# A change to a kernel

A Trainium2 kernel in raw Bass for eight cores. Each change is traced through the code before it is run; then its result is given, and at the end why.

## The inputs

From the reference program:

~~~python
D_MODEL = 2048
BATCH = 4
SEQ = 2048
DEPTH = 1
GRID_W = 64
CTX_LEN = 256
HEAD_DIM = 128
N_Q_HEADS = 12
N_KV_HEADS = 4
Q_PER_KV = N_Q_HEADS // N_KV_HEADS
N_FOURIER_GROUPS = 4
FOURIER_GROUP_DIM = 128
ATTN_WIDTH = N_Q_HEADS * HEAD_DIM
KV_WIDTH = N_KV_HEADS * HEAD_DIM
FOURIER_WIDTH = N_FOURIER_GROUPS * FOURIER_GROUP_DIM
IN_WIDTH = ATTN_WIDTH + 2 * KV_WIDTH + FOURIER_WIDTH
MIX_WIDTH = ATTN_WIDTH + FOURIER_WIDTH
D_FF = 4 * D_MODEL
Q_BLOCK = 128
ROPE_THETA = 10000.0
ROPE_AXIS_DIM = HEAD_DIM // 2
N_MOD = 6
EPS = 1e-6
kernel_name = "hybrid_gqa_fourier_dit_prefix_layer"
def setup_inputs(seed: int = 0) -> dict:
    key = jax.random.key(seed)
    ks = jax.random.split(key, 16)
    f32 = jnp.float32
    n = lambda k, shape, s: jax.random.normal(k, shape, f32) * s
    return {
        "x": n(ks[0], (BATCH, SEQ, D_MODEL), 1.0),
        "c": n(ks[1], (BATCH, D_MODEL), 1.0),
        "ctx": n(ks[2], (BATCH, CTX_LEN, D_MODEL), 1.0),
        "c_ctx": n(ks[3], (D_MODEL,), 1.0),
        "w_ada": n(ks[4], (DEPTH, D_MODEL, N_MOD * D_MODEL), D_MODEL ** -0.5),
        "b_ada": n(ks[5], (DEPTH, N_MOD * D_MODEL), 0.02),
        "norm1_g": 1.0 + n(ks[6], (DEPTH, D_MODEL), 0.02),
        "w_in": n(ks[7], (DEPTH, D_MODEL, IN_WIDTH), D_MODEL ** -0.5),
        "q_norm_g": 1.0 + n(ks[8], (DEPTH, HEAD_DIM), 0.02),
        "k_norm_g": 1.0 + n(ks[9], (DEPTH, HEAD_DIM), 0.02),
        "w_fourier": n(ks[10], (DEPTH, N_FOURIER_GROUPS, FOURIER_GROUP_DIM, FOURIER_GROUP_DIM), FOURIER_GROUP_DIM ** -0.5),
        "w_out": n(ks[11], (DEPTH, MIX_WIDTH, D_MODEL), MIX_WIDTH ** -0.5),
        "norm2_g": 1.0 + n(ks[12], (DEPTH, D_MODEL), 0.02),
        "w_mlp1": n(ks[13], (DEPTH, D_MODEL, D_FF), D_MODEL ** -0.5),
        "w_mlp2": n(ks[14], (DEPTH, D_FF, D_MODEL), D_FF ** -0.5),
        "final_norm_g": 1.0 + n(ks[15], (D_MODEL,), 0.02),
    }
~~~

## The kernel

This version passes the check below. Parts that the changes do not touch are left out, as marked.

~~~python
import heapq
from itertools import chain
import numpy as np
from contextlib import ExitStack
import concourse.bass as bass
import concourse.mybir as mybir
from concourse.bass_utils import run_bass_kernel_spmd
F32 = mybir.dt.float32
BF16 = mybir.dt.bfloat16
ALU = mybir.AluOpType
AF = mybir.ActivationFunctionType
AX = mybir.AxisListType
D = 2048
SEQ = 2048
BATCH = 4
NOWN = 1024
NQH = 12
NKV = 4
EPS = 1e-6
KB = 1024
ENGS = ('pe', 'act', 'dve', 'pool', 'sp')
LAT = {'pe': 0.16, 'act': 0.1, 'dve': 0.108, 'pool': 0.15, 'sp': 0.075}
TAIL = {'pe': 0.164, 'act': 0.12, 'dve': 0.09, 'pool': 0.15, 'sp': 0.0}
DMA_START = 4.5
DMA_RATE = 340e3
DMA_LAT = 2.0
PASSES = 8
class Rec:
    def __init__(self, nc):
        self.nc = nc
        self.ops = []
        self.base = {}
        self.dma_cnt = {}
        self.level = 0.0
        self.lag = 0
    def buf(self, name, off, shape, dt=F32):
        n = int(np.prod(shape))
        t = self.nc.alloc_sbuf_tensor_at(name, [128, n], dt, offset=self.sb0 + off)
        a = t[:, :]
        self.base[a.tensor.name] = ('S', off)
        if len(shape) == 2:
            a = a.rearrange("p (a b) -> p a b", a=shape[0])
        elif len(shape) == 3:
            a = a.rearrange("p (a b c) -> p a b c", a=shape[0], b=shape[1])
        return a
    def spans(self, ap):
# ... lines 47 to 65 left out
        return out
    def add(self, eng, fn, reads=(), writes=(), dur=0.1, dma=None, nbytes=0, level=None, after=(), far=((), ())):
        r = [x for a in reads for x in self.spans(a)] + [('D', i, i + 1) for i in far[0]]
        w = [x for a in writes for x in self.spans(a)] + [('D', i, i + 1) for i in far[1]]
        i = len(self.ops)
        if dma is not None:
            self.dma_cnt[dma] = self.dma_cnt.get(dma, 0) + 16
            ev = ('d', dma, self.dma_cnt[dma])
        else:
            ev = ('c', eng, i)
        self.ops.append(dict(i=i, eng=eng, fn=fn, r=r, w=w, dur=dur, dma=dma, nbytes=nbytes, ev=ev, after=after,
                             prio=(self.level if level is None else level, i + self.lag)))
        return i
    @staticmethod
    def fs(ap):
        n = 1
        for s in ap.shape[1:]:
            n *= s
        return n
    def mms(self, items, level=None, more=False):
        dur = 0.0
        for o, l, r, a, b in items:
# ... lines 88 to 96 left out
        def fn(e):
            for o, l, r, a, b in items:
                ins = e.matmul(o, lhsT=l, rhs=r, start=a, stop=b, skip_group_check=more)
            return ins
        self.add('pe', fn, [x for it in items for x in (it[1], it[2])], [it[0] for it in items], dur, level=level)
    def acc(self, out, pairs, step=4, level=None):
        n = len(pairs)
        for k in range(0, n, step):
            self.mms([(out, l, r, q == 0, q == n - 1) for q, (l, r) in list(enumerate(pairs))[k:k + step]], level)
    def trs(self, items, ident, level=None):
        def fn(e):
            for o, i_ in items:
                ins = e.transpose(out=o, in_=i_, identity=ident)
            return ins
        self.add('pe', fn, [it[1] for it in items] + [ident], [it[0] for it in items], 0.055 * len(items), level=level)
# ... lines 112 to 127 left out
    def tt(self, out, a, b, op, eng='dve', level=None):
        n = self.fs(out)
        if eng == 'dve':
            half = not self.inps(a, b) and all(x.dtype == BF16 for x in (out, a, b))
            dur = (n / (2 if half else 1) + 80 + 58 * self.inps(a, b)) / 960.
        else:
            dur = 0.25 + n * 1.85e-3
        self.add(eng, lambda e: e.tensor_tensor(out=out, in0=a, in1=b, op=op), [a, b], [out], dur, level=level)
    def stt(self, out, a, s, b, op0, op1, level=None):
        self.add('dve', lambda e: e.scalar_tensor_tensor(out=out, in0=a, scalar=s, in1=b, op0=op0, op1=op1),
                 [a, b] + ([] if isinstance(s, float) else [s]), [out], (self.fs(out) + 64 + 58 * self.inps(a, b)) / 960., level=level)
    def ts(self, out, a, s1, s2, op0, op1=None, level=None):
        kw = {} if op1 is None else dict(op1=op1)
        self.add('dve', lambda e: e.tensor_scalar(out=out, in0=a, scalar1=s1, scalar2=s2, op0=op0, **kw),
                 [a] + [s for s in (s1, s2) if s is not None and not isinstance(s, float)], [out],
                 (self.fs(out) / (1 if self.inps(a) else 2) + 64) / 960., level=level)
    def copy(self, out, in_, eng='dve', level=None):
        if eng == 'act':
            self.add('act', lambda e: e.copy(out=out, in_=in_), [in_], [out], 0.051 + self.fs(in_) / 1.2e3, level=level)
        else:
            self.add('dve', lambda e: e.tensor_copy(out=out, in_=in_), [in_], [out], (self.fs(out) + 50) / 960., level=level)
    def inps(self, *aps):
        return any(self.base[a.tensor.name][0] == 'P' for a in aps)
    def memset(self, out, v, eng='dve', level=None):
        self.add(eng, lambda e: e.memset(out, v), [], [out], 0.1, level=level)
    def dma(self, q, out, in_, key, load=True, level=None, after=(), far=((), ())):
        nb = 4 * 128 * (self.fs(out) if load else self.fs(in_))
        return self.add(q, lambda e: e.dma_start(out=out, in_=in_), [] if load else [in_], [out] if load else [],
                        0.55 if q == 'pool' else 0.45, dma=key, nbytes=nb, level=level, after=after, far=far)
# ... lines 157 to 162 left out
        index = {s: {c: k for k, c in enumerate(sorted(cuts[s]))} for s in cuts}
# ... lines 164 to 230 left out
    def list_schedule(self, took):
# ... lines 232 to 251 left out
        while len(order) < len(ops):
            best = None
            for e in ENGS:
# ... lines 255 to 258 left out
                else:
                    continue
                if best is None or t < best[0]:
                    best = (t, e)
            t, e = best
            while pend[e] and pend[e][0][0] <= t:
                _, p, i = heapq.heappop(pend[e])
                heapq.heappush(avail[e], (p, i))
# ... lines 267 to 270 left out
            done = free[e] + TAIL[e]
            if op['dma'] is not None:
                issued[e].append((free[e], i))
                done = free[e] + took[i]
            op['t1'] = done
            order.append(op)
            for q in succ[i]:
                if i not in ops[q]['pre']:
                    est[q] = max(est[q], free[e])
                else:
                    same = ops[q]['eng'] == e and op['dma'] is None
                    to = ops[q]['eng']
                    est[q] = max(est[q], free[e] if same and e == 'pe' else done + (0.1 if same else LAT[to]))
                npred[q] -= 1
                if npred[q] == 0:
                    heapq.heappush(pend[ops[q]['eng']], (est[q], ops[q]['prio'], q))
        return order, issued
    def plan(self):
# ... lines 289 to 296 left out
        for op in self.order:
# ... lines 298 to 301 left out
            for q, hard in op['pre'].items():
                o = self.ops[q]
                if o['dma'] is not None:
                    evs.append((0, o['ev'][1], o['ev'][2], q))
                elif o['eng'] == eng == 'pe':
                    continue
                else:
                    evs.append((1, o['eng'], pos[q], q))
            for kind, a, b, q in sorted(evs, key=lambda x: (x[0], x[1], -x[2])):
                k = ('d', a) if kind == 0 else ('c', a)
                if kn.get(k, -1) >= b:
                    continue
                waits.append((kind, a, b, q))
                kn[k] = b
                if kind == 1:
                    signal.add(q)
                for k2, v in snap[q].items():
                    if kn.get(k2, -1) < v:
                        kn[k2] = v
            op['waits'] = waits
# ... lines 322 to 328 left out
    def emit(self, stack):
# ... lines 330 to 333 left out
        esem = {e: stack.enter_context(nc.semaphore('s_' + e)) for e in ENGS}
        dsem = {k: stack.enter_context(nc.semaphore('d_' + str(k))) for k in self.dma_cnt}
        per = {e: [o for o in self.order if o['eng'] == e] for e in ENGS}
        def run(name, eng):
            for op in per[name]:
# ... lines 339 to 343 left out
                ins = op['fn'](eng)
                if op['dma'] is not None:
                    ins.then_inc(dsem[op['dma']], 16)
                elif op['i'] in self.sig:
                    ins.then_inc(esem[name], 1)
            if name == 'sp':
                for k, v in self.dma_cnt.items():
                    if k.startswith('out'):
                        eng.wait_ge(dsem[k], v)
        with nc.Block() as block:
            @block.tensor
            def _(e):
                run('pe', e)
            @block.scalar
            def _(e):
                run('act', e)
            @block.vector
            def _(e):
                run('dve', e)
            @block.gpsimd
            def _(e):
                run('pool', e)
            @block.sync
            def _(e):
                run('sp', e)
ORDER = [8, 14, 10, 12, 9, 15, 11, 13, 0, 6, 2, 4, 1, 7, 3, 5, 16, 17]
KSEQ = [4, 5, 8, 7, 9, 6, 10, 0, 11, 1, 12, 2, 13, 3, 14, 15, 16, 17]
KORDER = [ORDER[n] for n in KSEQ if n < 16]
NPAIR = 32
GROUPS = [10, 9, 9, 4]
KH = max(GROUPS)
QUADS = (3, 0, 1, 2)
DORDER = [(0, 1, 2, 3, 4, 5, 6, 7), (7, 6, 1, 0, 3, 2, 5, 4), (0, 1, 2, 3, 4, 5, 6, 7)]
STAY = (6, 7)
BETWEEN = {(0, 0): 0, (1, 0): 1, (1, 4): 2, (2, 0): 3}
PARTS = [(0, 0, 512), (1, 0, 256), (1, 256, 384), (1, 384, 512)]
LAST = [[(12, 4, 'pool', 1), (0, 4, 'dve', 2), (4, 4, 'dve', 2), (8, 4, 'dve', 2)],
        [(12, 4, 'pool', 1), (0, 4, 'dve', 2), (4, 4, 'dve', 2), (8, 4, 'dve', 2)],
        [(12, 4, 'pool', 2), (0, 4, 'dve', 4), (4, 4, 'dve', 4), (8, 4, 'dve', 4)],
        [(12, 4, 'pool', 2), (0, 4, 'dve', 4), (4, 4, 'dve', 4), (8, 4, 'dve', 4)]]
CB = {}
CF = {}
def _slots():
    o = 0
    for n, w in (('ident', 128), ('ones', 128), ('selb', 384), ('dft2', 16), ('rr2', 8)):
        CB[n] = (o, w)
        o += w
    CB['_'] = (o, 0)
    o = 0
    for n, w in (('g1', 16), ('g2', 16), ('fg', 16), ('bada', 96), ('c', 32), ('qg', 256), ('kg', 256), ('dmask', 1), ('sgn', 1)):
        CF[n] = (o, w)
        o += w
    CF['_'] = (o, 0)
_slots()
def build_program():
    nc = bass.Bass("TRN2", target_bir_lowering=False)
    R = Rec(nc)
    def din(name, shape, dt=F32):
        return nc.dram_tensor(name, list(shape), dt, kind="ExternalInput").ap()
# ... lines 403 to 409 left out
    w1_d = din("w1", [NPAIR * 128, 4 * 1024])
    w2_d = din("w2", [(len(GROUPS) - 1) * 8 * 128, 4 * KH * 128])
    w2l_d = din("w2l", [128, 16 * 1024])
    wf_d = din("w_f", [128, 512])
# ... lines 414 to 422 left out
    mid_d = nc.dram_tensor("mid", [32 * 128, 512], F32, kind="Internal").ap()
    out_d = nc.dram_tensor("out", [2 * 16 * 128, 512], F32, kind="ExternalOutput").ap()
    with ExitStack() as st:
        slab_bytes = 207 * KB + 768
        st.enter_context(nc.sbuf_tensor("slab", [128, slab_bytes // 4], F32))
        R.sb0 = nc.sbuf_base - slab_bytes
        psum = [st.enter_context(nc.psum_tensor("ps_%d" % b, [128, 512], F32)) for b in range(8)]
        PS = [p[:, :] for p in psum]
        for b in range(8):
            R.base[PS[b].tensor.name] = ('P', b * 2048)
        PSB = [p[:, :].bitcast(BF16) for p in psum]
        o = [0]
        def small(name, shape, dt=F32):
            n = int(np.prod(shape)) * (2 if dt == BF16 else 4)
            b = R.buf(name, o[0], shape, dt)
            o[0] += -(-n // 32) * 32
            return b
# ... lines 440 to 449 left out
        BV = small('bv', [512])
# ... lines 451 to 453 left out
        IDF, RHO = [R.buf(n_, o[0] + 512 * i, [128]) for i, n_ in enumerate(('identf', 'rho'))]
        SQA = small('sqa', [512])
        o_sqa = o[0] - 2 * KB
        assert o[0] <= 11.5 * KB, o[0]
        def cbv(n):
            return cb[:, CB[n][0]:CB[n][0] + CB[n][1]]
        def cfv(n):
            return cf[:, CF[n][0]:CF[n][0] + CF[n][1]]
# ... lines 462 to 465 left out
        qg2, kg2 = cfv('qg'), cfv('kg')
        def at(name, kb, shape, dt=F32):
            return R.buf(name, int((kb - 0.5 if kb < 144 else kb) * KB), shape, dt)
        H = [at('h_%d' % i, 12 + 4 * i, [16, 128], BF16) for i in range(8)]
        WU = at('wu', 60, [16, 512], BF16)
        WV = at('wv', 76, [16, 512], BF16)
        WK = at('wk', 92, [16, 512], BF16)
        WQ = [at('wq_0', 60, [16, 512], BF16), at('wq_1', 44, [16, 512], BF16)]
        Ue = at('ue', 44, [4, 512], BF16)
        Uo = at('uo', 48, [4, 512], BF16)
        HF = [at('hf_%d' % i, 52 + 4 * i, [16, 128], BF16) for i in range(2)]
        qT = [at('qT_%d' % i, kb, [4, 1024], BF16) for i, kb in enumerate((76, 92, 100))]
        mixF = at('mixF', 84, [4, 1024], BF16)
        kT = at('kT', 108, [4, 2304], BF16)
        V = at('v', 126, [18, 4, 130], BF16)
        AD0 = [at('wada_%d' % i, 108 + 8 * i, [16, 256], BF16) for i in range(4)]
        ADM = [at('wadm', 160, [16, 256], BF16)]
        AD1 = [at('wadb_%d' % i, 144 + 8 * i, [16, 256], BF16) for i in range(3)]
        XS = [at('xs_%d' % i, kb, [16, 128]) for i, kb in enumerate((144, 152, 160, 192, 176, 184))]
        XI = [4, 1, 5, 2, 0, 3, 0, 1, 2, 3, 0, 1, 2, 3, 0, 1, 1, 0]
        SQ = [at('sqx_%d' % i, kb, [16, 128], BF16) for i, kb in enumerate((168, 200))]
        Y = [at('y_%d' % i, 176 + 2 * i, [512]) for i in range(4)]
        YL = Y + [at('yl_%d' % i, kb, [512]) for i, kb in enumerate((186, 190, 172, 174))]
        YK = [at('yk_%d' % i, kb, [512]) for i, kb in enumerate((168, 170, 174))]
        T1 = [at('t1_%d' % i, 184 + 2 * i, [512]) for i in range(2)]
        T2 = [at('t2_%d' % i, 188 + 2 * i, [512]) for i in range(2)]
        XB = [at('xb_%d' % i, 192 + i, [512], BF16) for i in range(2)]
        BR = [at('br_%d' % i, 192 + i, [512], BF16) for i in range(2)]
        BRQ = [at('brq_%d' % i, 84 + i, [512], BF16) for i in range(2)]
        BK, BKC, BVD = [at(n, 194 + 2 * i, [512]) for i, n in enumerate(('bk', 'bkc', 'bvd'))]
        BQ = [R.buf('bq_0', o_sqa, [512]), at('bq_1', 196, [512])]
        ROP = [at('rope_%d' % i, 200 + i, [2, 128]) for i in range(2)]
        RQ = [at('ropeq_%d' % i, 198 + 6 * i, [4, 128]) for i in range(2)]
        ROG = [at('ropeg_%d' % i, 202 + i, [256]) for i in range(2)]
        UA = at('ua', 204, [512])
        CT = at('dftc', 144, [4, 512], BF16)
        ST = at('dfts', 148, [4, 512], BF16)
        AB = [at('ab_%d' % i, 156 + i, [512], BF16) for i in range(4)]
        WCS = at('wcs', 204, [3, 4, 128], BF16)
        RR = at('rr', 152, [4, 512], BF16)
        WFT = at('wft', 156, [512])
        CCS = at('ccs', 158, [256])
        PT = [at('pt_%d' % i, (168, 169, 170, 171, 172, 173, 206)[i], [512], BF16) for i in range(7)]
        OT = [at('ot_%d' % i, 174 + i, [4, 128], BF16) for i in range(2)]
        WO = [at('wo_%d' % i, 12 + 16 * i, [16, 512], BF16) for i in range(4)]
        A0 = [at('acc_0', 144, [8, 512]), at('acc_1', 176, [8, 512])]
        A1 = at('acc_2', 108, [16, 512])
        H20 = at('h2_0', 160, [16, 512], BF16)
        H21 = [at('h2_1', 140, [4, 512], BF16), at('h2_2', 192, [12, 512], BF16)]
        SQN = [at('sqn_%d' % i, 204 + i, [512], BF16) for i in range(2)]
        SQB = at('sqb', 206, [512], BF16)
        TMP = [BV, cf[:, CF['qg'][0]:CF['qg'][0] + 512]]
        HSA = at('hs_a', 144, [8, 512], BF16)
        HS1 = at('hs_1', 152, [8, 512], BF16)
        HS2 = at('hs_2', 176, [8, 512], BF16)
        WC = [at('wc_%d' % i, 60 + 8 * i, [4, 8, 128], BF16) for i in range(2)]
        WRAW = [at('wr_%d' % i, 12 + 5 * i, [2, KH, 128], BF16) for i in range(4)]
        WSUM = [at('ws_%d' % i, 32 + 2.5 * i, [KH, 128], BF16) for i in range(4)]
        A2 = [at('a2_%d' % i, kb, [KH, 512], BF16) for i, kb in enumerate((76, 86, 96, 42, 108, 118, 128))]
        AL = at('al', 52, [8, 512], BF16)
        PL = [A2[c][:, KH - 1, :] for c in range(7)] + [AL[:, i, :] for i in range(8)] + [at('al_1', 188, [512], BF16)]
        PLS = [PL[7:11], PL[11:15], PL[0:4], PL[4:7] + PL[15:16]]
        TT = ([at('tt_%d' % i, kb, [512]) for i, kb in enumerate((106, 184, 186, 204))] + TMP + [SQA])
        W2L = [at('wl_%d' % i, kb, [n, 8, 128], BF16) for i, (kb, n) in enumerate(((140, 2), (200, 2), (138, 1), (190, 1), (76, 4), (86, 4), (108, 2)))]
        AR = [at('ar_%d' % i, 60 + 2 * i, [512]) for i in range(8)]
        AF_ = {k: at('accf_%d' % i, kb, [4, 512]) for i, (k, kb) in enumerate((((0, 0), 60), ((1, 0), 68), ((0, 2), 144), ((1, 2), 152),
                                                                            ((0, 1), 160), ((0, 3), 168), ((1, 1), 176), ((1, 3), 192)))}
        TN = [at('tn_%d' % i, 96 + 2 * i, [512]) for i in range(2)]
        def ACCF(tg, d):
            return AF_[tg, d // 4][:, d % 4, :]
        def ACC(tg, d):
            return A1[:, d, :] if tg else A0[d // 8][:, d % 8, :]
        def H2(tg, k):
            if tg == 0:
                return H20[:, k, :]
            return H21[0][:, k, :] if k < 4 else H21[1][:, k - 4, :]
        def rows(t, i, n=128):
            return t[i * n:(i + 1) * n, :]
        cnt = {}
        def rot(name, n):
            cnt[name] = cnt.get(name, -1) + 1
            return cnt[name] % n
        R.level = 0
        R.dma('sp', cf, cf_d[:, :], 'cf')
        R.dma('sp', IDF, idf_d[:, :], 'idf')
        R.dma('pool', cb, cb_d[:, :], 'cb')
        R.memset(shp, 0.0)
# ... lines 553 to 555 left out
        def ada(i, slots, key, dlevel, level, banks, after=(), parts=1):
            m, sub = i // 8, i % 8
            s = rot(key, len(slots))
            w = slots[s]
            kk = 16 // parts
            for q in range(parts):
                d = R.dma('pool', w[:, kk * q:kk * q + kk, :].rearrange("p k n -> p (k n)"), rows(wada_d, i)[:, 256 * kk * q:256 * kk * (q + 1)],
                          '%s%d_%d' % (key, s, q), level=dlevel, after=after)
                after = [d]
            R.level = level
            b = banks[rot('adab', len(banks))]
            R.mms([(PS[b][:, 2 * j:2 * j + 2], w[:, k, 128 * j:128 * (j + 1)], st_[:, k, :], k == 0, k == 15)
                   for j in range(2) for k in range(16)])
# ... lines 569 to 579 left out
        def bias_rows(w, bank, level, br=BR):
            R.level = level
            R.mms([(PS[bank][32 * j:32 * j + 32, :], shp[:, q + j, :], w[:, q + j, :], q == 0, q == 12)
                   for q in range(0, 16, 4) for j in range(4)])
            R.copy(br[0], PS[bank])
            R.tt(br[1], PS[bank], br[0], ALU.subtract)
        def bias_bc(sel, bank, dst, br=BR):
            R.mms([(PS[bank], sel, br[0], True, False), (PS[bank], sel, br[1], False, True)])
            R.copy(dst, PS[bank])
        def bias_col(w, bank, dst, scale):
            R.mms([(PS[bank][:, q:q + 1], w[:, k, q * 128:(q + 1) * 128], shp[:, k, 0:1], k == 0, k == 15)
                   for q in range(4) for k in range(16)])
            R.ts(dst, PS[bank][:, 0:4], scale, None, ALU.mult)
        def load_win(cbk, dst, key, level, after=()):
            for q in range(2):
                after = [R.dma('pool', dst[:, 8 * q:8 * q + 8, :].rearrange("p k n -> p (k n)"),
                               rows(win_d, cbk)[:, 4096 * q:4096 * (q + 1)], '%s_%d' % (key, q), level=level, after=after)]
            return after
        def load_quarter(w, w_d, q, key, level, after):
            return [R.dma('pool', w[:, 4 * q:4 * q + 4, :].rearrange("p k n -> p (k n)"), w_d[:, 2048 * q:2048 * (q + 1)],
                          '%s_%d' % (key, q), level=level, after=after)]
# ... lines 601 to 605 left out
        def evac(out, in_, which, n=2):
            R.copy(out, in_, 'act' if rot(which, n) == 0 else 'dve')
        def head_norm(y, slot, on_act=False):
            t2 = T2[slot]
            c = qst[:, rot('qst', 16), :]
            if on_act:
# ... lines 612 to 620 left out
        def h3(a):
            return a.rearrange("p (h d) -> p h d", h=4)
        def qk(bank, y, rstd, bias, rope, g2, dst, late=False, slot=None, on_act=False):
            if late:
                R.tt(y, y, bias, ALU.add)
            else:
                R.stt(y, PS[bank], rstd, bias, ALU.mult, ALU.add)
            s = rot('t12', 2) if slot is None else slot
            t1, t2, xb = T1[s], T2[s], XB[s]
            rh = head_norm(y, s, on_act)
            if rope is None:
                R.tt(h3(t1), h3(y), g2[:, 0:128].unsqueeze(1).to_broadcast([128, 4, 128]), ALU.mult)
            else:
# ... lines 634 to 648 left out
        def qk_out(xb, dst, tbank):
            R.trs([(PSB[tbank][:, h * 128:(h + 1) * 128], xb[:, h * 128:(h + 1) * 128]) for h in range(4)], ident)
            evac(dst, PSB[tbank][:, 0:512].rearrange("p (h n) -> p h n", h=4), 'evk')
        NF = 6
# ... lines 653 to 679 left out
        NLATE = 8
        def vu(n):
# ... lines 682 to 706 left out
            def proj(w, b, step=4):
                R.acc(PS[b], [(h[:, k, :], w[:, k, :]) for k in range(16)], step)
                return b
# ... lines 710 to 715 left out
            def keys():
# ... lines 717 to 719 left out
                if n < NLATE:
                    R.act(y, PS[b], AF.Copy, scale=rstd)
                def link(slot=None):
                    R.level = 1
                    rope = None
                    if r == 0:
                        c = rot('ropek', 16)
                        assert ORDER[n] == KORDER[c]
                        rope = ROP[c // 2 % 2]
                        if c % 2 == 0:
                            R.dma('sp', rope.rearrange("p k n -> p (k n)"), rows(ropek_d, c // 2), 'rope%d' % (c // 2 % 2))
                        rope = rope[:, c % 2, :]
                    qk(b, y, rstd, BKC if r else BK, rope, kg2, kT[:, :, t * 128:(t + 1) * 128], n < NLATE, slot, True)(7 - rot('tb', 2))
# ... lines 733 to 758 left out
        def load_wq(cbk, level):
            load_win(cbk, WQ[cbk % 2], 'wq%d' % (cbk % 2), level)
# ... lines 761 to 763 left out
        R.level = 1.6
# ... lines 765 to 769 left out
        def mb():
            return 4 + rot('misc', 2)
# ... lines 772 to 817 left out
        def q_block(cbk, pbanks, tbanks, tiles=range(8)):
            w = WQ[cbk % 2]
            bq = BQ[cbk % 2]
            if cbk:
                bias_rows(w, tbanks[rot('tq', len(tbanks))], R.level)
                bias_bc(selb[0], tbanks[rot('tq', len(tbanks))], bq)
            for t in tiles:
                h, rstd = hslot[t]
                b = pbanks[rot('pq', len(pbanks))]
                R.acc(PS[b], [(h[:, k, :], w[:, k, :]) for k in range(16)])
                yield qk(b, Y[rot('yd', 4)], rstd, bq, RQ[t // 4][:, t % 4, :], qg2, qT[cbk][:, :, t * 128:(t + 1) * 128])
        def load_rq(i):
            R.dma('sp', RQ[i].rearrange("p k n -> p (k n)"), ropeq_d[:, 512 * i:512 * (i + 1)], 'ropeq%d' % i)
        load_rq(0)
        load_rq(1)
        R.level = 1.8
# ... lines 834 to 864 left out
        R.level = 2
        SC = float(128) ** -0.5
        late = []
        sides = side()
        AHEAD = 60
# ... lines 870 to 895 left out
            def out(ot=ot, q=q):
                b = 6 + rot('tq', 2)
                R.trs([(PSB[b][:, i * 128:(i + 1) * 128], ot[:, i, :]) for i in range(4)], ident)
                R.copy(q, PSB[b][:, 0:512])
            late.append(out)
        late.pop(0)()
        R.level = 3
# ... lines 903 to 906 left out
        def square_sum(a, i, ps):
            if i == 0:
                R.act(SQA, a, AF.Square)
                return
            sq = SQN[rot('sqn', 2)]
            R.act(sq, a, AF.Square)
            if i < 14:
                R.tt(SQB if i == 13 else SQA, SQA, sq, ALU.add, eng='pool')
            if i == 13:
                R.mms([(ps, ones, SQB, True, False)])
            if i > 13:
                R.mms([(ps, ones, sq, False, i == 15)])
        def rstd_row(ps):
            R.act(ps, ps, AF.Ln, scale=1.0 / D, bias=EPS)
            R.act(ps, ps, AF.Exp, scale=-0.5)
        def mix(k, tg):
            return (qT + [mixF])[k // 4][:, k % 4, tg * 512:(tg + 1) * 512]
        def norm2(tg):
            rstd_row(PS[6 + tg])
            for d in range(16):
                s = rot('tmp', 2)
                tm = TMP[s]
                R.tt(tm, ACC(tg, d), PS[6 + tg], ALU.mult)
                R.act(H2(tg, d), tm, AF.Identity, scale=gs2[:, d:d + 1], bias=modcol[:, 3, d, 0:1])
# ... lines 931 to 939 left out
        R.level = 3
        for tg in range(2):
            for d in (8, 12, 0, 4):
                src = A1[:, d:d + 4, :] if tg else A0[d // 8][:, d % 8:d % 8 + 4, :]
                R.dma('sp', mid_d[(tg * 16 + d) * 128:(tg * 16 + d + 4) * 128, :].rearrange("(g p) n -> p g n", p=128),
                      src, 'ms%d_%d' % (tg, d), load=False, far=((), range(tg * 16 + d, tg * 16 + d + 4)))
        h0, h21 = H20, H21[1]
        B11, B21, B12, B22 = [h0[:, 0:4, :], h0[:, 4:8, :]], [h0[:, 8:12, :], h0[:, 12:16, :]], [H21[0], h21[:, 0:4, :]], [h21[:, 4:8, :], h21[:, 8:12, :]]
        def two(buf):
            return [buf[:, 0:4, :], buf[:, 4:8, :]]
        def combine(dst, a, b, op):
            for d_, a_, b_ in zip(dst, a, b):
                R.tt(d_, a_, b_, op)
        R.ts(ng, modcol[:, 5, :, 0], -1.0, None, ALU.mult)
        R.level = 4
        gcol, ncol = (lambda d: modcol[:, 5, d, 0:1]), (lambda d: ng[:, d:d + 1])
        flat = lambda a: a.rearrange("p k n -> p (k n)")
        def temp():
            return TT[rot('tt', len(TT))]
        def squared(dst, src, tmp):
            R.act(tmp, src, AF.Relu)
            R.act(dst, tmp, AF.Square)
        def slots(j):
            return [A2[c][:, j, :] for c in range(7)]
        def a2_sums(of):
            b11, b22, b12, b21, s1, s2, s3 = of
            R.tt(s2, b11, b12, ALU.add)
            R.tt(s3, b21, b22, ALU.add)
            R.tt(b21, b11, b21, ALU.subtract)
            R.tt(s1, b11, b22, ALU.add)
            R.tt(b12, b22, b12, ALU.subtract)
        for p in range(2):
            R.dma('pool', WC[p].rearrange("p q k n -> p (q k n)"), rows(w1_d, p), 'wc%d' % p)
        combine(two(HSA), B11, B21, ALU.subtract)
        for tg in range(2):
            for p in range(2):
                for f in range(2):
                    b = rot('ab', 6)
                    qd = [QUADS.index(2 * f), QUADS.index(2 * f + 1)]
                    R.acc(PS[b], [(WC[p][:, qd[k // 8], k % 8, :], H2(tg, k)) for k in range(16)])
                    squared(A2[((0, 3), (2, 1))[tg][f]][:, p, :], PS[b], TT[rot('tc', 3)])
# ... lines 981 to 986 left out
        class Unit:
            def __init__(self, n, src, kh, b11, b22, b3, b4, b1, b6, b7):
                self.n, self.src, self.kh = n, src, kh
                self.P, self.Q, self.R = [PS[3 * (n % 2) + i] for i in range(3)]
                self.rhs = dict(m5=b22, m2=b11, m3=b3, m4=b4, m1=b1, m6=b6, m7=b7)
                wa, wb = WRAW[2 * (n % 2)], WRAW[2 * (n % 2) + 1]
                half = lambda w, i: w.rearrange("p a k n -> p (a k n)")[:, i * kh * 128:(i + 1) * kh * 128]
                self.a22, self.a11, self.a12, self.a21 = half(wa, 0), half(wa, 1), half(wb, 0), half(wb, 1)
                self.w = wa, wb
            def load(self, i):
                n = 2 * self.kh * 128
                return R.dma('pool', self.w[i].rearrange("p a k n -> p (a k n)")[:, 0:n], self.src[:, n * i:n * i + n], 'wr%d' % (2 * (self.n % 2) + i))
            def sums(self):
                n = self.kh * 128
                self.s1, self.s5, self.s2 = [flat(WSUM[rot('ws', 4)])[:, 0:n] for _ in range(3)]
                R.tt(self.s1, self.a11, self.a22, ALU.add)
                R.tt(self.s5, self.a11, self.a12, ALU.add)
                R.tt(self.s2, self.a21, self.a22, ALU.add)
                R.tt(self.a12, self.a22, self.a12, ALU.subtract)
                R.tt(self.a21, self.a11, self.a21, ALU.subtract)
            def product(self, bank, w, m, start, stop):
                r = self.rhs[m]
                for k in range(0, self.kh, 4):
                    R.mms([(bank, w[:, i * 128:(i + 1) * 128], r[i], start and i == 0, stop and i == self.kh - 1)
                           for i in range(k, min(k + 4, self.kh))], more=not start)
            def first(self):
                self.s, self.r = temp(), temp()
                self.product(self.P, self.a22, 'm4', True, True)
                R.copy(self.s, self.P, 'act')
            def second(self):
                self.product(self.Q, self.a11, 'm3', True, True)
                R.tt(self.s, self.s, self.Q, ALU.add)
            def mid(self):
                self.product(self.R, self.s1, 'm1', True, True)
                self.take_r()
                self.product(self.P, self.s5, 'm5', False, True)
                self.take_12()
                self.product(self.Q, self.s2, 'm2', False, True)
                self.take_21()
            def last(self):
                self.product(self.P, self.a12, 'm7', False, True)
                self.take_11()
                self.product(self.Q, self.a21, 'm6', False, True)
                self.take_22()
        class Up(Unit):
            def __init__(self, n, pair, dst):
                pick = lambda *parts: [t[:, i, :] for t in parts for i in range(4)]
                self.dst = dst
                super().__init__(n, rows(w1_d, pair), 8, pick(*B11), pick(*B22), pick(*B12), pick(*two(HSA)), pick(*two(HS1)), pick(*two(HS2)), pick(*B21))
            def take_r(self):
                R.copy(self.r, self.R, 'act')
            def take_12(self):
                t = temp()
                R.tt(t, self.P, self.s, ALU.subtract)
                squared(self.dst[2], t, t)
            def take_21(self):
                R.tt(self.s, self.Q, self.s, ALU.subtract)
                squared(self.dst[3], self.s, self.s)
            def take_11(self):
                t = temp()
                R.tt(t, self.r, self.P, ALU.subtract)
                squared(self.dst[0], t, t)
            def take_22(self):
                R.tt(self.r, self.r, self.Q, ALU.subtract)
                squared(self.dst[1], self.r, self.r)
                if len(self.dst) == 7:
                    a2_sums(self.dst)
        class Down(Unit):
            def __init__(self, n, g, d, kh):
                self.d, self.g = d, g
                pick = lambda c: [A2[c][:, i, :] for i in range(kh)]
                super().__init__(n, rows(w2_d, 8 * g + d), kh, *[pick(c) for c in (0, 1, 2, 3, 4, 5, 6)])
                self.spots = [(0, d), (1, d), (0, d + 8), (1, d + 8)]
                self.end = g == len(GROUPS) - 2
                self.at = [ACCF(*k) if self.end else AR[d % 2 * 4 + i] for i, k in enumerate(self.spots)]
                self.col = [f(d + 8 * i) for f in (gcol, ncol) for i in range(2)]
            def fetch(self):
                if self.g == 1 and self.d in STAY:
                    return
                for i, (tg, d) in enumerate(self.spots):
                    t = tg * 16 + d
                    R.dma('sp', self.at[i], rows(mid_d, t), 'al%d' % t if self.end else 'ar%d' % (self.d % 2 * 4 + i), far=((t,), ()))
            def keep(self, i):
                if not self.end and not (self.g == 0 and self.d in STAY):
                    tg, d = self.spots[i]
                    t = tg * 16 + d
                    R.dma('sp', rows(mid_d, t), self.at[i], 'as%d' % (self.d % 2 * 4 + i), load=False, far=((), (t,)))
            def take(self, i, c, src):
                R.stt(self.at[i], src, self.col[c], self.at[i], ALU.mult, ALU.add)
            def take_r(self):
                self.take(0, 0, self.R)
                self.take(3, 1, self.R)
                self.take(1, 2, self.s)
                self.take(2, 3, self.s)
            def take_12(self):
                self.take(1, 0, self.P)
                self.keep(1)
            def take_21(self):
                self.take(2, 1, self.Q)
                self.keep(2)
            def take_11(self):
                self.take(0, 2, self.P)
                self.keep(0)
            def take_22(self):
                self.take(3, 3, self.Q)
                self.keep(3)
        units = []
        base = 0
        plain = NPAIR - GROUPS[-1]
        for g, size in enumerate(GROUPS[:-1]):
            units += [(Up, base + j, slots(j)) for j in range(size) if base + j > 1]
            base += size
            for i, d in enumerate(DORDER[g]):
                if (g, i) in BETWEEN:
                    j = BETWEEN[g, i]
                    units.append((Up, plain + j, PLS[j]))
                units.append((Down, g, d, size))
        made = {}
        def load(i, half):
            if i < len(units):
                if half == 0:
                    made[i] = units[i][0](i, *units[i][1:])
                return made[i].load(half)
        def load_late(k, after=()):
            lo = sum(w.shape[1] for w in W2L[:k])
            n = W2L[k].shape[1]
            R.dma('pool', W2L[k].rearrange("p d j n -> p (d j n)"), w2l_d[:, 1024 * lo:1024 * (lo + n)], 'wl%d' % k, after=after)
        fetched = []
        for i in range(2):
            load(i, 0)
            load(i, 1)
        made[0].sums()
        for i, spec in enumerate(units):
            u = made[i]
            u.first()
            if i:
                made[i - 1].last()
                sent = load(i + 1, 1)
            u.second()
            if i >= len(units) - 5 and i < len(units) - 1:
                load_late(i - len(units) + 5, [sent])
            u.mid()
            if i + 1 < len(units):
                made[i + 1].sums()
            load(i + 2, 0)
            ahead = [j for j in range(i + 1, min(i + 3, len(units))) if units[j][0] is Down][:1]
            if ahead and (spec[0] is Down or ahead[0] == i + 1) and ahead[0] not in fetched:
                fetched.append(ahead[0])
                made[ahead[0]].fetch()
        for k in (4, 5, 6):
            load_late(k)
        made[len(units) - 1].last()
        W2LF = [w[:, i, :, :].rearrange("p j n -> p (j n)") for w in W2L for i in range(w.shape[1])]
        LASTB = [[PLS[i][c] for c in cc for i in range(4)] for cc in ((0, 3), (2, 1))]
        def stage_b(d, tg, lo=0, hi=512):
            bank = 4 + rot('bb', 4)
            R.acc(PS[bank][:, lo:hi], [(W2LF[d][:, j * 128:(j + 1) * 128], LASTB[tg][j][:, lo:hi]) for j in range(8)])
            a = ACCF(tg, d)[:, lo:hi]
            R.stt(a, PS[bank][:, lo:hi], modcol[:, 5, d, 0:1], a, ALU.mult, ALU.add)
        for n, (tg, lo, hi) in enumerate(PARTS):
            w = hi - lo
            for d in range(16):
                R.level = 4
                stage_b(d, tg, lo, hi)
                a = ACCF(tg, d)[:, lo:hi]
                if n == 0:
                    square_sum(a, d, PS[n])
                else:
                    sq = SQN[rot('sqn', 2)][:, lo:hi]
                    R.act(sq, a, AF.Square)
                    R.mms([(PS[n][:, lo:hi], ones, sq, d == 0, d == 15)])
# ... lines 1158 to 1164 left out
            for d0, g, eng, step in LAST[n]:
                grp = lambda d, m: AF_[tg, d // 4][:, d % 4:d % 4 + m, lo:hi]
                for d in range(d0, d0 + g, step):
                    a = grp(d, step)
                    R.tt(a, a, (rp if eng == 'dve' else rb).unsqueeze(1).to_broadcast([128, step, w]), ALU.mult, eng=eng)
                R.dma('sp', out_d[(tg * 16 + d0) * 128:(tg * 16 + d0 + g) * 128, lo:hi].rearrange("(g p) n -> p g n", p=128), grp(d0, g),
                      'out%d' % rot('out', 4), load=False)
        R.emit(st)
    build_program.rec = R
    return nc
def _order(h):
    out = []
    for p in (h, 1 - h):
        k = 2 * np.arange(256) + p
        four = [k, 1024 - k, SEQ - k, 1024 + k]
        if p == 0:
            for a, v in zip(four, (0, 512, 1536, 1024)):
                a[0] = v
        out += four
    return np.concatenate(out)
_CONST_CACHE = {}
def _consts():
# ... lines 1187 to 1190 left out
    inv = 10000.0 ** (-np.arange(0, 64, 2, dtype=np.float64) / 64.0)
    ar = (t // 64)[:, None] * inv[None, :]
    ac = (t % 64)[:, None] * inv[None, :]
    cos = np.concatenate([np.cos(ar), np.cos(ac)] * 2, axis=1)
    sin = np.concatenate([np.sin(ar), np.sin(ac)], axis=1)
    rope = np.concatenate([cos[:, 0:64], sin], axis=1)
    c = np.arange(128)
# ... lines 1198 to 1200 left out
    for h in range(2):
# ... lines 1202 to 1208 left out
        C, S = np.cos(ang), np.sin(ang)
# ... lines 1210 to 1228 left out
        cb[0, o:o + 8] = rr[:, 512:514].reshape(8)
        half.append(dict(dft_c=tab(C), dft_s=tab(S), dft_r=np.ascontiguousarray(rr[:, 0:512].reshape(1, 2048).astype(f)), cb=cb,
                         rope_k=np.ascontiguousarray(rope[order].astype(f).reshape(16, 128, 128)[KORDER].reshape(8, 2, 128, 128).transpose(0, 2, 1, 3).reshape(1024, 256)),
                         rope_q=np.ascontiguousarray(rope[order[0:1024]].astype(f).reshape(8, 128, 128).transpose(1, 0, 2).reshape(128, 1024))))
    _CONST_CACHE.update(half=half, ch=np.ascontiguousarray(ch.astype(f)))
    return _CONST_CACHE
def _in_maps(x, c, ctx, c_ctx, w_ada, b_ada, norm1_g, w_in, q_norm_g, k_norm_g, w_fourier,
             w_out, norm2_g, w_mlp1, w_mlp2, final_norm_g):
    K = _consts()
    f = np.float32
    A = lambda a: np.ascontiguousarray(np.asarray(a, dtype=f))
# ... lines 1240 to 1242 left out
    def cols(w, n):
        w = np.asarray(w, dtype=f)
        return A(w.reshape(16, 128, -1, n).transpose(2, 1, 0, 3)).reshape(-1, 16 * n)
# ... lines 1246 to 1251 left out
    t2 = np.asarray(w_mlp2[0], dtype=f).reshape(NPAIR, 2, 128, 2, 8, 128)
    w2 = np.zeros((len(GROUPS) - 1, 8, 128, 4 * KH * 128), f)
    at = 0
    for g, size in enumerate(GROUPS[:-1]):
        q = t2[at:at + size].transpose(4, 2, 3, 1, 0, 5).reshape(8, 128, 4, size * 128)[:, :, list(QUADS)]
        w2[g, :, :, 0:4 * size * 128] = q.reshape(8, 128, -1)
# ... lines 1258 to 1289 left out
def unpack(results):
    out = np.zeros((BATCH, SEQ, D), np.float32)
    for core in range(8):
        b, h = core // 2, core % 2
        o = np.asarray(results[core]["out"]).reshape(2, 16, 128, 512).transpose(0, 3, 1, 2).reshape(NOWN, D)
        out[b, _order(h)[0:NOWN]] = o
    return out
_PROG = {}
def kernel(**inputs):
    if 'nc' not in _PROG:
        _PROG['nc'] = build_program()
    res = run_bass_kernel_spmd(_PROG['nc'], _in_maps(**inputs), core_ids=list(range(8)))
    return unpack(res.results)
~~~

## The check

Each version is built for the chip and then run in the instruction-level simulator with its race detector on. The run must end, and the outputs must be finite and agree with the reference within bounds. A version can fail by a data race, a semaphore race, a deadlock, NaN or inf, wrong values, a read of memory that it has not written, or a refusal by the build. The simulator fills memory that was never written with NaN and refuses most reads of bytes that still belong to an earlier tile.

## Change 1, to the kernel above

~~~diff
--- before.py
+++ after.py
@@ -375,7 +375,8 @@
 QUADS = (3, 0, 1, 2)
 DORDER = [(0, 1, 2, 3, 4, 5, 6, 7), (7, 6, 1, 0, 3, 2, 5, 4), (0, 1, 2, 3, 4, 5, 6, 7)]
 STAY = (6, 7)
-BETWEEN = {(0, 0): 0, (1, 0): 1, (1, 4): 2, (2, 0): 3}
+PLACE = [(0, 1, 2, 0, 1, 2, 0, 1), (1, 0, 2, 1, 0, 2, 1, 0)]
+BETWEEN = {(1, 0): (2,), (2, 0): (0, 1, 3)}
 PARTS = [(0, 0, 512), (1, 0, 256), (1, 256, 384), (1, 384, 512)]
 LAST = [[(12, 4, 'pool', 1), (0, 4, 'dve', 2), (4, 4, 'dve', 2), (8, 4, 'dve', 2)],
         [(12, 4, 'pool', 1), (0, 4, 'dve', 2), (4, 4, 'dve', 2), (8, 4, 'dve', 2)],
@@ -526,8 +527,8 @@
         PL = [A2[c][:, KH - 1, :] for c in range(7)] + [AL[:, i, :] for i in range(8)] + [at('al_1', 188, [512], BF16)]
         PLS = [PL[7:11], PL[11:15], PL[0:4], PL[4:7] + PL[15:16]]
         TT = ([at('tt_%d' % i, kb, [512]) for i, kb in enumerate((106, 184, 186, 204))] + TMP + [SQA])
-        W2L = [at('wl_%d' % i, kb, [n, 8, 128], BF16) for i, (kb, n) in enumerate(((140, 2), (200, 2), (138, 1), (190, 1), (76, 4), (86, 4), (108, 2)))]
-        AR = [at('ar_%d' % i, 60 + 2 * i, [512]) for i in range(8)]
+        W2L = [at('wl_%d' % i, kb, [n, 8, 128], BF16) for i, (kb, n) in enumerate(((140, 2), (200, 2), (138, 1), (12, 5), (108, 2), (76, 4)))]
+        AR = [at('ar_%d' % i, (60 + 2 * i) if i < 8 else (36 + 2 * i), [512]) for i in range(12)]
         AF_ = {k: at('accf_%d' % i, kb, [4, 512]) for i, (k, kb) in enumerate((((0, 0), 60), ((1, 0), 68), ((0, 2), 144), ((1, 2), 152),
                                                                             ((0, 1), 160), ((0, 3), 168), ((1, 1), 176), ((1, 3), 192)))}
         TN = [at('tn_%d' % i, 96 + 2 * i, [512]) for i in range(2)]
@@ -1058,19 +1059,20 @@
                 super().__init__(n, rows(w2_d, 8 * g + d), kh, *[pick(c) for c in (0, 1, 2, 3, 4, 5, 6)])
                 self.spots = [(0, d), (1, d), (0, d + 8), (1, d + 8)]
                 self.end = g == len(GROUPS) - 2
-                self.at = [ACCF(*k) if self.end else AR[d % 2 * 4 + i] for i, k in enumerate(self.spots)]
+                self.slot = 0 if self.end else 4 * PLACE[g][DORDER[g].index(d)]
+                self.at = [ACCF(*k) if self.end else AR[self.slot + i] for i, k in enumerate(self.spots)]
                 self.col = [f(d + 8 * i) for f in (gcol, ncol) for i in range(2)]
             def fetch(self):
                 if self.g == 1 and self.d in STAY:
                     return
                 for i, (tg, d) in enumerate(self.spots):
                     t = tg * 16 + d
-                    R.dma('sp', self.at[i], rows(mid_d, t), 'al%d' % t if self.end else 'ar%d' % (self.d % 2 * 4 + i), far=((t,), ()))
+                    R.dma('sp', self.at[i], rows(mid_d, t), 'al%d' % t if self.end else 'ar%d' % (self.slot + i), far=((t,), ()))
             def keep(self, i):
                 if not self.end and not (self.g == 0 and self.d in STAY):
                     tg, d = self.spots[i]
                     t = tg * 16 + d
-                    R.dma('sp', rows(mid_d, t), self.at[i], 'as%d' % (self.d % 2 * 4 + i), load=False, far=((), (t,)))
+                    R.dma('sp', rows(mid_d, t), self.at[i], 'as%d' % (self.slot + i), load=False, far=((), (t,)))
             def take(self, i, c, src):
                 R.stt(self.at[i], src, self.col[c], self.at[i], ALU.mult, ALU.add)
             def take_r(self):
@@ -1097,9 +1099,7 @@
             units += [(Up, base + j, slots(j)) for j in range(size) if base + j > 1]
             base += size
             for i, d in enumerate(DORDER[g]):
-                if (g, i) in BETWEEN:
-                    j = BETWEEN[g, i]
-                    units.append((Up, plain + j, PLS[j]))
+                units += [(Up, plain + j, PLS[j]) for j in BETWEEN.get((g, i), ())]
                 units.append((Down, g, d, size))
         made = {}
         def load(i, half):
@@ -1118,22 +1118,26 @@
         made[0].sums()
         for i, spec in enumerate(units):
             u = made[i]
-            u.first()
+            turn = i and spec[0] is Down and units[i - 1][0] is Up and len(units[i - 1][2]) == 7
+            if not turn:
+                u.first()
             if i:
                 made[i - 1].last()
                 sent = load(i + 1, 1)
+            if turn:
+                u.first()
             u.second()
-            if i >= len(units) - 5 and i < len(units) - 1:
-                load_late(i - len(units) + 5, [sent])
+            if i >= len(units) - 4:
+                load_late(i - len(units) + 4, [x for x in (sent,) if x is not None])
             u.mid()
             if i + 1 < len(units):
                 made[i + 1].sums()
             load(i + 2, 0)
-            ahead = [j for j in range(i + 1, min(i + 3, len(units))) if units[j][0] is Down][:1]
-            if ahead and (spec[0] is Down or ahead[0] == i + 1) and ahead[0] not in fetched:
-                fetched.append(ahead[0])
-                made[ahead[0]].fetch()
-        for k in (4, 5, 6):
+            for j in (i + 1, i + 2):
+                if j < len(units) and units[j][0] is Down and j not in fetched and (j == i + 1 or not made[j].end):
+                    fetched.append(j)
+                    made[j].fetch()
+        for k in (4, 5):
             load_late(k)
         made[len(units) - 1].last()
         W2LF = [w[:, i, :, :].rearrange("p j n -> p (j n)") for w in W2L for i in range(w.shape[1])]
~~~

### Trace

1. The hunks, in order.
 - `PLACE` gives a slot 0..2 per Down of groups 0 and 1. `BETWEEN` now maps to tuples: Up 2 before group 1's Downs, Ups 0, 1, 3 before group 2's.
 - `W2L`: six buffers instead of seven, at 140, 200, 138, 12, 108, 76 KiB with 2, 2, 1, 5, 2, 4 chunks. `AR`: twelve tiles; 8..11 at 52..58 KiB.
 - `Down.at` and the keys `ar%d`, `as%d` use `self.slot + i`.
 - The unit list iterates the tuples.
 - The loop: `turn` moves `first()` behind the previous unit's `last()`; late loads start at `len(units) - 4`; Downs fetch up to two units ahead; the tail loads k = 4, 5.

2. Unit list. Group 0: pairs 2..9 give Ups 0..7, Downs 8..15. Group 1: Ups 16..24, the Up with `PLS[2]` at 25, Downs 26..33. Group 2: Ups 34..42, then `PLS[0]`, `PLS[1]`, `PLS[3]` at 43, 44, 45, Downs 46..53. The total is 54 and pairs 28..31 each appear once, as before.

3. Are `PLS` results overwritten before `LASTB` reads them? `PLS[2]` is row 9 of A2[0..3], at 85, 95, 105 and 51 KiB. It is written by unit 25, after group 0's last Down product: unit 15's `last()` is recorded at i=16. Groups 1 and 2 have size 9 and use rows 0..8. `PLS[0]` and `PLS[1]` are AL, 52..60, written at 43 and 44. `PLS[3]` is row 9 of A2[4..6] plus 188..189. Nothing later in the Downs writes these bytes.

4. AR[8..11] lie at 52..60, exactly on AL. Users are group 0 indices 2 and 5 and group 1 indices 2 and 5 (units 28 and 31). The last `keep` is recorded by `made[31].last()` at i=32; AL is first written by unit 43. The stores list `self.at[i]` among their reads, so the overwrite has a recorded dependence. Group 2 uses ACCF only. The overlap closes.

5. Slot rotation with the two-ahead fetch. At i=6 the loop creates unit 8 by `load(i + 2, 0)`, then fetches it into slot 0. At i=7 unit 9 goes to slot 1; at i=8 unit 10 to slot 2; at i=9 unit 11 to slot 0. Unit 8's slot is released by `made[8].last()`, recorded earlier in i=9. In general unit i+2 takes the slot of i-1. Group 1 places 1, 0, 2, 1, 0, 2, 1, 0: index 3 takes index 0's slot, index 4 takes 1's, 5 takes 2's, 6 takes 3's, 7 takes 4's. All are recorded after the old unit's `last()`.

6. The `STAY` tiles are neither stored in group 0 nor fetched in group 1. d=6 is group 0 index 6, slot 0; in group 1 it is index 1, slot 0. d=7 is index 7, slot 1, then index 0, slot 1. Does a fetch hit them between? Group 1's first real fetch is unit 28 at i=26, slot 2; unit 29 into slot 1 comes at i=27 after `made[26].last()`; unit 30 into slot 0 at i=28 after `made[27].last()`. Values survive.

7. Group 2 fetches are guarded by `j == i + 1 or not made[j].end`. At i=44 unit 46 is skipped; at i=45 it is fetched before `made[45].last()` is recorded. Its targets for d=0 are 60..62, 68..70, 144..146 and 152..154. Unit 45's last reads `m7` = B21 (168..176) and `m6` = HS2 (176..184). HSA and HS1, which the targets overlap, were last read in `first` and `mid`, already recorded. Unit 50 (d=4), the first to touch 160, 168, 176 and 192, is fetched at i=49, after all Ups.

8. `turn`. It is true where a Down follows a seven-destination Up. Unit 8 follows unit 7: its `first()` reads A2[3], whose row 7 is used by unit 7's `a2_sums`, b21 in `of`, so recording it after `made[7].last()` is necessary. Units 26 and 46 follow a four-destination Up; the sums of 24 and 42 were recorded at i=25 and i=43. The deferred order is right in every group. At i=0 `turn` is 0 and `first()` runs.

9. Temporaries under `turn`: unit 7 takes a, a+1; unit 6's last takes a+2; unit 7's take_12 a+3; its take_11 a+4; unit 8 takes a+5, a+6. `TT` has seven entries, so no live one is reused. PSUM: unit 8's P is bank 0, unit 7 uses 3..5; no group is mixed.

10. Raw weights under `turn`: `load(i + 1, 1)` precedes `first()`, but writes the other parity's second WRAW buffer, while `first()` reads `a22` in its own first buffer. It closes.

11. Late loads. i=50, 51, 52, 53 give k=0..3. k=0 at 140..144 replaces h2_1, k=1 at 200..204 replaces rows 8..11 of h2_2, both last read by Ups; k=2 occupies 138..140, behind A2[6] ending at 138. ACCF (1,3) ends at 200 and tt_3 starts at 204, so neither is hit.

12. k=3 covers 12..22, WRAW[0] and WRAW[1]. Is it too early? Even units use them; the last is 52, whose `last()` is recorded at i=53 before `load_late(3, ...)`. Unit 53 is odd and uses 22..32. `sent` is None there, from `load(54, 1)`, and the list filter drops it. `load(55, 0)` does nothing. It closes.

13. k=4 at 108..112 and k=5 at 76..84 are recorded after unit 53's `mid`, before its `last`. That `last` reads A2[6] (m7) and A2[5] (m6), at 128..138 and 118..128. A2[4] and A2[0] were read in `mid`. Row 9 of each, 117 and 85, lies outside the loads.

14. Chunk bookkeeping: offsets `lo` are 0, 2, 4, 5, 10, 12, total 16, so `W2LF` still has 16 entries in column order. Each DMA is contiguous per row, issued on the pool queue; the Trainium skill's DMA page allows a cast there.

15. Semaphores: `ar` and `as` gain four keys each, `wl` loses one, seven more in all. The total cannot be formed, because key lines are left out; the skill gives 256 per core. Two DMAs on one `ar` key are separated by the takes of the first. Two on one `as` key are separated by the fetch into the tile, which depends on the earlier store, or by the `STAY` chain. No two in flight share a key, which the skill warns about.

16. DRAM `mid`: group 1's fetch of t follows group 0's `keep` of t, tied by `far` entries; unit 28 reads tiles 1, 17, 9, 25, stored by unit 9. The bodies of `spans` and schedule and parts of `plan` are left out, but the recorded accesses are complete.

17. Weighing: no fault was found. The riskiest new access is the load of wl_3 over WRAW[0..1], closed by `made[i - 1].last()` being recorded before it at i=53; next is AR over AL, closed by the move of `PLS[0]` and `PLS[1]` to group 2. The forecast is a pass, with the unseen semaphore total as the small remainder.

Verdict before the run: it passes the check (chance of passing: 91 in 100).

### Result

The version passed the check. It also gave the right result on a Trainium2 chip.

## Why change 1 passed

A near version read memory that it had not written, or went out of bounds:

~~~text
RuntimeError: Attempt to read data for sbuf tensor hs_a_164 (id: 128) accessed memory that's potentially conflicting with
  - accf_2_210 (line 38, 
~~~

From that version to this one:

~~~diff
--- before.py
+++ after.py
@@ -1135,5 +1135,5 @@
             load(i + 2, 0)
             for j in (i + 1, i + 2):
-                if j < len(units) and units[j][0] is Down and j not in fetched:
+                if j < len(units) and units[j][0] is Down and j not in fetched and (j == i + 1 or not made[j].end):
                     fetched.append(j)
                     made[j].fetch()
~~~

The tightest place is the fetch of the first group 2 Down, unit 46 (`d` = 0). It loads `ACCF(0, 8)` into `accf_2` at 144..146 KiB and `ACCF(1, 8)` into `accf_3` at 152..154, over `HSA` (144..152) and `HS1` (152..160). Unit 45, the last Up, still reads `HSA` as `m4` in `first()` and `HS1` as `m1` in `mid()`. The guard `(j == i + 1 or not made[j].end)` skips unit 46 at i=44 and records its fetch at the end of i=45, after both reads. Unit 45's remaining `last()` reads `B21` (168..176) as `m7` and `HS2` (176..184) as `m6`, so it is untouched.

The near version lacks only this guard. It records unit 46's fetch at i=44, ahead of unit 45's `first()`, so `HSA` is read after `accf_2` has claimed its bytes. The message names exactly that pair, `hs_a` and `accf_2`; it does not name the unit, but unit 45's `first()` is the only read of `HSA` recorded after that fetch. The deciding rule comes from the code: dependences follow record order, so a tile may be fetched over another only after the last recorded read of the old one. `AR` tiles share no bytes with `HSA` or `HS1`, and `PLACE` rotates them over three slots, so group 0 and 1 Downs may be fetched two ahead.

The trace in hindsight. The forecast was right. Step 7 decided it: it named the guard, the 144 and 152 KiB targets and the last reads of `HSA` and `HS1`. Step 8 is false in "whose row 7 is used by unit 7's `a2_sums`": unit 7 is pair 9 and gets `slots(9)`, so the row is 9; its conclusion about recording order stands. Step 17 called `wl_3` "the riskiest new access", while the near run shows that the unguarded fetch of step 7 breaks. Step 16 rests on `spans`, schedule and `plan`, left out in whole or in part, and step 15 could not form the semaphore total; the pass and the chip run settle both doubts for this version.

To carry over. When prefetching one unit further ahead into buffers that overlay older operands, find the last recorded read of each overlaid tile and check that the fetch is recorded after it, separately for each group's destination buffers.
